# A change to a kernel

A Trainium2 kernel in raw Bass. Each change is traced through the code before it is run; then its result is given, and at the end why.

## The inputs

From the reference program:

~~~python
D_MODEL = 2048
BATCH = 1
SEQ = 256
DEPTH = 2
CHUNK = 64
N_A = max(1, DEPTH // 2)
N_B = DEPTH - N_A
EPS = 1e-6
PLE_DIM = 256
D_FF = 4 * D_MODEL
SSM_EXPAND = 2
D_INNER = SSM_EXPAND * D_MODEL
SSM_HEADDIM = 64
SSM_HEADS = D_INNER // SSM_HEADDIM
SSM_GROUPS = 8
SSM_STATE = 128
CONV_W = 4
GN = SSM_GROUPS * SSM_STATE
CONV_DIM = D_INNER + 2 * GN
IN_PROJ_DIM = D_INNER + CONV_DIM + SSM_HEADS
MLA_HEADS = 16
QK_NOPE = 128
QK_ROPE = 64
QK_HEAD = QK_NOPE + QK_ROPE
V_HEAD = 128
Q_LORA = 512
KV_LORA = 512
ROPE_THETA = 10000.0
Q_BLOCK = 128
kernel_name = 'yoco_mamba2_mla_hybrid'
~~~

The reference program's inputs, by name, type and shape:

~~~text
x: float32 [1, 256, 2048]
p: float32 [2, 1, 256, 256]
positions: int32 [1, 256]
ln_mix: float32 [2, 2048]
ln_mlp: float32 [2, 2048]
mlp_w1: float32 [2, 2048, 8192]
mlp_w2: float32 [2, 8192, 2048]
ple_norm: float32 [2, 2048]
ple_gate_w: float32 [2, 2048, 2048]
ple_proj_w: float32 [2, 256, 2048]
ssm_in_w: float32 [1, 2048, 10304]
ssm_conv_w: float32 [1, 4, 6144]
ssm_conv_b: float32 [1, 6144]
ssm_dt_bias: float32 [1, 64]
ssm_a_log: float32 [1, 64]
ssm_d: float32 [1, 64]
ssm_norm: float32 [1, 4096]
ssm_out_w: float32 [1, 4096, 2048]
kv_in_norm: float32 [2048]
w_dkv: float32 [2048, 512]
ckv_norm: float32 [512]
w_kr: float32 [2048, 64]
w_uk: float32 [512, 2048]
w_uv: float32 [512, 2048]
k_nope_norm: float32 [128]
k_rope_norm: float32 [64]
w_dq: float32 [1, 2048, 512]
cq_norm: float32 [1, 512]
w_uq: float32 [1, 512, 3072]
q_nope_norm: float32 [1, 128]
q_rope_norm: float32 [1, 64]
mla_out_w: float32 [1, 2048, 2048]
~~~

## The kernel

This version passes the check below. Parts that the changes do not touch are left out, as marked.

~~~python
import math
from contextlib import ExitStack
from itertools import chain
import numpy as np
import concourse.bass as bass
from concourse import mybir
F32, F32R, BF16, I32 = mybir.dt.float32, mybir.dt.float32r, mybir.dt.bfloat16, mybir.dt.int32
ALU, ACT, AX = mybir.AluOpType, mybir.ActivationFunctionType, mybir.AxisListType
P = 128
TOK, NT = 256, 2
D = 2048
KT = D // P
# ... lines 13 to 15 left out
D_INNER, HEADS, HDIM, GROUPS, STATE, CONV_W = 2 * D, 64, 64, 8, 128, 4
GW = D_INNER // GROUPS
# ... lines 18 to 20 left out
COL_Z, COL_X, COL_B = 0, D_INNER, 2 * D_INNER
# ... lines 22 to 28 left out
NB = D // 512
RAW, SPL = 8, 4
# ... lines 31 to 42 left out
BLOCKS = (4, 4, 3, 3, 3, 3)
X_PAIR, Z_PAIR = "BBABAB", "AABABA"
# ... lines 45 to 49 left out
OUT_TAIL = [[(sum(BLOCKS) + 4 * m + n, "BA"[n % 2]) for n in range(NB)] for m in range(3)]
# ... lines 51 to 55 left out
class Walk:
    def __init__(self, eng):
        self.eng, self.k, self.busy = eng, {}, {}
    def at(self, name, k, div=1):
        return k // div
    def tick(self, name):
        k = self.k.get(name, 0)
        self.k[name] = k + 1
        return k
    def now(self, name, less=0):
        return self.at(name, self.k.get(name, 0) - less)
    def skip(self, name, n=1):
        self.k[name] = self.k.get(name, 0) + n
def trunk_kernel(nc, x, p, positions, ln_mix, ln_mlp, mlp_w1, mlp_w2, ple_norm, ple_gate_w, ple_proj_w,
# ... lines 70 to 73 left out
    with ctx:
        def sb(name, shape, dt=F32):
            return ctx.enter_context(nc.sbuf_tensor(name, shape, dt))
        def sem(name):
            return ctx.enter_context(nc.semaphore(name))
        NH = NT * QUAD
        h = sb("h", [P, NT, D])
        xa_both = sb("xa", [P, KT, 2, TOK], F32R)
        xa = xa_both[:, :, 0], xa_both[:, :, 1]
        ya = sb("ya_hi", [P, KT, TOK], F32R), sb("ya_lo", [P, KT, TOK], F32R)
# ... lines 84 to 88 left out
        pt = sb("pt_hi", [P, 2, TOK], F32R), sb("pt_lo", [P, 2, TOK], F32R)
# ... lines 90 to 92 left out
        vt = sb("vt", [P, 4 * P])
# ... lines 94 to 96 left out
        ssq, rstd = sb("ssq", [P, 6, NT, NB]), sb("rstd", [P, 6, NT])
        power, rstd_sq = sb("power", [P, 7, 16]), sb("rstd_sq", [P, 2, NT])
        r_sb, sq_sb, tmp = sb("r_sb", [P, NT, 512]), sb("sq_sb", [P, NT, 512]), sb("tmp", [P, 4, TOK])
# ... lines 100 to 103 left out
        at = [0]
# ... lines 105 to 114 left out
        bct = part(2, GROUPS, TOK)
        late = at[0]
        dec_all = part(NT * GH * P)
        dec = [dec_all[:, b * GH * P:(b + 1) * GH * P].rearrange("p (h l) -> p h l", h=GH) for b in range(NT)]
        shifted = part(NT, 512)
        xdt = shifted.rearrange("p t (h d) -> p t h d", h=GH)
        sz = part(NT, 512)
        bg, cbd = part(2, TOK), part(NT, P)
        cbo = [half[:, 10, 0:P] for half in ya]
# ... lines 124 to 129 stand in the diff
        xw = tmp[:, 0:2, :].rearrange("p a b -> p (a b)").rearrange("p (a b) -> p a b", a=GH)
        carried = tmp[:, 2:4, :].rearrange("p a b -> p (a b)").rearrange("p (a b) -> p a b", a=GH)
        at[0] = 0
        vrows, pos_f, freq = part(4, P), part(NT), part(HALF)
        ang, turns = part(NT, HALF), part(NT, HALF)
        at[0] = late
        pad = [part(NT, HEADS) for _ in range(4)]
        at[0] = 0
        prj, p_sb = part(NT, D), part(NT, PLE)
        at[0] = 0
# ... lines 140 to 150 left out
        krow_t = prob_t[0:ROPE, 0:TOK]
        ksq = sqf[:, :, 0:512]
        table = [part(NT, HALF) for _ in range(4)]
        acc_a, acc_b = [ctx.enter_context(nc.psum_tensor(f"acc_{n}", [P, 2, 512], F32)) for n in "ab"]
        bank = [acc_a[:, 0], acc_a[:, 1], acc_b[:, 0], acc_b[:, 1]]
        tp = ctx.enter_context(nc.psum_tensor("tp", [P, 4, TOK], F32))
        mid_both = ctx.enter_context(nc.psum_tensor("mid", [P, 2, 512], F32))
        mid = [mid_both[:, 0], mid_both[:, 1]]
        acc = {"A": bank[0:2], "B": bank[2:4], "M": mid}
        tflat = tp[:, :, :].rearrange("p a b -> p (a b)")
        ttok = tflat.rearrange("p (t n) -> p t n", t=NT)
        tbank = tflat[:, 0:512]
        halves = {"A": acc_a[:, :, :], "B": acc_b[:, :, :], "M": mid_both[:, :, :],
# ... lines 164 to 174 left out
        s_x = [None] + [sem(f"x_in{n}") for n in range(1, NB)]
        S = {n: sem(n) for n in (
            "hi",
            "lo",
            "used",
            "ahi",
            "act",
# ... lines 182 to 259 left out
        taps_t = vt[:, V_CONV:V_CONV + 5 * CONV_TILES].rearrange("p (k c) -> p k c", k=CONV_W + 1)
        in_w, out_w = ssm_in_w[0], ssm_out_w[0]
        def c512(start):
            return slice(start, start + 512)
        def row_tiles(weight):
            return weight.rearrange("(r p) n -> p r n", p=P)
# ... lines 266 to 268 left out
        def _(sp):
            w = Walk(sp)
            def load(view, dst=lambda v: v):
                g = w.tick("G")
# ... lines 273 to 288 stand in the diff
            sp.dma_start(vrows[0:ln_mix.shape[0] * KT, 0], ln_mix.rearrange("l (a b) -> (l a) b", b=P))\
                .then_inc(S["mix"], 16)
            for k in range(KT // 2):
                first_chunk(k)
                if k in (2, 4):
                    blk = k // 2 + 1
                    sp.dma_start(h[:, :, c512(512 * blk)], x_in[:, :, c512(512 * blk)]).then_inc(s_x[blk], 16)
            for n, v in enumerate((ssm_dt_bias[0], ssm_a_log[0], ssm_d[0], q_rope_norm[0], k_rope_norm)):
                sp.dma_start(bc[:, n], v.partition_broadcast(P)).then_inc(S["loads"], 16)
            sp.dma_start(pos_i[:, :], positions[0].rearrange("(t p) -> p t", p=P),
                         allow_slow_non_contiguous=True).then_inc(S["loads"], 16)
# ... lines 300 to 327 stand in the diff
                for q in range(3):
                    for j in range(1, 4):
                        unit(up, c512(q * D + 512 * j))
                    for n in range(NB):
                        unit(down, c512(512 * n), q * KT)
                    unit(up, c512(q * D + D))
                for j in range(1, 4):
                    unit(up, c512(3 * D + 512 * j))
                for n in range(NB):
                    unit(down, c512(512 * n), 3 * KT)
            def gates(layer):
                v = row_tiles(ple_proj_w[layer])
                for n in range(NB):
                    load(v[:, :, c512(512 * n)])
                for n in range(NB):
                    unit(ple_gate_w[layer], c512(512 * n))
            mlp(0)
            gates(0)
            unit(w_dq[0], c512(0))
            load(row_tiles(w_kr), narrow)
            unit(w_dkv, c512(0))
            uq, uk, uv = row_tiles(w_uq[0]), row_tiles(w_uk), row_tiles(w_uv)
            def q_heads(i):
                for col, cols in ((0, 512), (512, Q2)):
                    for k in range(2):
                        load(uq[:, 2 * k:2 * k + 2, i * (QUAD * QH) + col:i * (QUAD * QH) + col + cols],
                             lambda v, cols=cols: v[:, :, 0:cols])
            def kv_heads(i):
                for v in (uk, uv):
                    for k in range(2):
                        load(v[:, 2 * k:2 * k + 2, c512(i * 512)])
            wo = row_tiles(mla_out_w[0])
            def out_rows(tiles, blocks):
                for n in blocks:
                    for k in tiles:
# ... lines 363 to 379 left out
            for n in range(NB - 1):
                sp.wait_ge(S["hadd"], done + n)
                sp.dma_start(o[:, :, c512(512 * n)], h[:, :, c512(512 * n)]).then_inc(S["outd"], 16)
            for n, (t, a, b) in enumerate(LAST_PIECES):
                cols = slice(D - 512 + a, D - 512 + b)
                sp.wait_ge(S["hadd"], done + NB - 1 + n)
                sp.dma_start(o[:, t, cols], h[:, t, cols]).then_inc(S["outd"], 16)
            sp.wait_ge(S["outd"], 16 * (NB + 1))
        @block.gpsimd
        def _(pool):
            w = Walk(pool)
            def own(ins):
                ins.then_inc(S["po"], 1)
                w.tick("po")
                pool.wait_ge(S["po"], w.now("po"))
# ... lines 395 to 427 left out
            taps = ssm_conv_w[0].rearrange("k (a b) -> (k a) b", b=P)
# ... lines 429 to 438 left out
            def stream_root(n):
                pool.wait_ge(S["sums"], (n + 1) * NB)
# ... lines 441 to 449 left out
            pool.wait_ge(S["vt"], 2)
# ... lines 451 to 453 left out
            for i in range(GROUPS):
# ... lines 455 to 458 left out
                pool.wait_ge(S["tm"], i + NB + 1)
                pool.tensor_copy(bg, bct[:, :, i:i + 1, :].rearrange("p a o t -> p (a o) t"))
                pool.tensor_copy(hqg, hq[:, :, i * GH:(i + 1) * GH])
                pool.tensor_copy(gng, vt[:, V_SSM + 4 * i:V_SSM + 4 * i + 4]).then_inc(S["gp"], 1)
                pool.wait_ge(S["ys"], i + 1)
                root(ysum, GW, yroot).then_inc(S["yr"], 1)
# ... lines 465 to 487 left out
        def _(act):
# ... lines 489 to 504 left out
            def unit(jobs=None, halves=8, cols=512, gains=None):
                before = w.k.get("G", 0)
                for n in range(halves):
                    if gains is None:
                        split(cols)
                    else:
                        split_gained(gains + 2 * n)
                    for job in (jobs or {}).get(n, ()):
                        job(before)
            def take(dst, pair, signal, func=ACT.Copy, n=None, late=0, root=None):
                def job(before):
                    act.wait_ge(S["used"], w.at("G", before + late))
                    for t in range(NT):
                        scale = 1.0 if n is None else rstd[:, n, t:t + 1]
                        last = act.activation(dst(t), acc[pair][t][:, 0:dst(t).free_size()], func, scale=scale)
                    w.tick(signal)
                    last.then_inc(S[signal], 1)
                return job
            def act_hi(dst, src=None, event=None):
                def job(before=None):
                    name = event or "tm"
                    act.wait_ge(S[name], w.at(name, w.tick(name) + 1))
                    w.tick("ahi")
                    act.activation(dst, tmp[:, :, :] if src is None else src, ACT.Copy)\
                        .then_inc(S["ahi"], 1)
                return job
            def squares(src, dst, signal):
# ... lines 532 to 537 left out
                last.then_inc(S[signal], 1)
            def sums(n, blk, event="hadd"):
                def job(before=None):
                    if event == "hadd":
                        act.wait_ge(S["hadd"], w.at("hadd", w.tick("hadd") + 1))
                    squares(lambda t: h[:, t, c512(512 * blk)], lambda t: ssq[:, n, t, blk:blk + 1], "sums")
                return job
            def tiles(dst, blk):
                return dst[0][:, 4 * blk:4 * blk + 4]
            for m in range(2):
                cols = slice(TOK * m, TOK * m + TOK)
                act.dma_start(h[:, :, cols], x_in[:, :, cols]).then_inc(s_x0[m], 16)
            act.dma_start(h[:, :, c512(512)], x_in[:, :, c512(512)]).then_inc(s_x[1], 16)
            act.wait_ge(S["warm"], 1)
            act.activation(junk[:, 0, 0:16], power[:, 0], ACT.Copy)
            def take_narrow(dst, pair, late=1):
                def job(before):
                    act.wait_ge(S["used"], before + late)
                    src = acc[pair][0][0:HEADS, 0:TOK] if pair else dt_psum
                    act.activation(dst, src, ACT.Copy).then_inc(S["nt"], 1)
# ... lines 558 to 571 left out
            def rows_out(pair):
                return take(lambda t: r_sb[:, t], pair, "xr", n=0)
            def conv_first(taps):
                def job(before=None):
                    act.wait_ge(S["Tc"], w.at("Tc", w.tick("Tc") + 1))
                    for j in range(4):
                        last = act.activation(tmp[:, j], tp[:, j], ACT.Identity,
                                              scale=taps[:, CONV_W - 1, j:j + 1],
                                              bias=taps[:, CONV_W, j:j + 1])
                    w.tick("c0")
                    last.then_inc(S["c0"], 1)
                return job
            def conv_silu(dst, src=None):
                def job(before=None):
                    act.wait_ge(S["cv"], w.at("cv", w.tick("cv") + 1))
                    w.tick("si")
                    act.activation(dst, tmp[:, :, :] if src is None else src, ACT.Silu).then_inc(S["si"], 1)
# ... lines 589 to 598 stand in the diff
                    .then_inc(S["cst"], 1)
                act.wait_ge(S["cst"], 1)
                for t in range(NT):
                    act.dma_start(cs_dram[t].rearrange("(h l) -> h l", l=P), cs_t[:, t]).then_inc(S["cs_out"], 16)
            def decays(before=None):
# ... lines 604 to 606 left out
            def cb_between(before=None):
                act.wait_ge(S["Tcb"], w.at("Tcb", w.tick("Tcb") + 1))
                w.tick("off")
                act.activation(cbo[0], tflat[:, P:2 * P], ACT.Copy)
                act.wait_ge(S["xd"], w.at("xd", w.tick("xd") + 1))
                act.activation(xw_parts[0], xw.rearrange("p h d -> p (h d)"), ACT.Copy).then_inc(S["off"], 1)
# ... lines 613 to 620 stand in the diff
            def x_sums(blk):
                def job(before=None):
                    for arrived in s_x0 if blk == 0 else (s_x[blk],):
                        act.wait_ge(arrived, 16)
                    sums(0, blk, None)()
                return job
            def first_hi(blk):
                return act_hi(tiles(xa, blk), first_tmp[blk])
            def half_hi(m):
                return act_hi(xa[0][:, 2 * m:2 * m + 2], tmp[:, 2 * m:2 * m + 2])
# ... lines 631 to 634 left out
            for n in range(4):
# ... lines 636 to 640 left out
                    late_silu = jobs[7]
                    jobs = {1: [rope_sines], 2: [take_narrow(dt_t, None, 0)], 3: jobs[3], 5: [softplus], 6: jobs[5]}
                if n == 1:
                    jobs[2] = late_silu
# ... lines 645 to 670 stand in the diff
                    def second_term(before):
                        act.wait_ge(S["used"], before)
                        for m, half in enumerate((pp[0] + "M", "T" + pp[1])[j % 2]):
                            w.tick("r")
                            act.activation(k_t[:, 2 * m:2 * m + 2], halves[half][:, :, TOK:2 * TOK], ACT.Copy)                                .then_inc(S["r"], 1)
                    return {3: [second_term], 5: [act_hi(tiles(ya, j), q_t, "sq")]}
# ... lines 677 to 682 left out
                w.skip("hadd", 3 * NB)
# ... lines 684 to 686 left out
                for j in range(3):
                    jobs = {5: [sums(n + 1, j), act_hi(tiles(xa, j))]}
                    if j == 2:
                        jobs[0] = [act_hi(pt[0][:, :, :], tp[:, 0:2, :], "Tp")]
                    unit(jobs)
            def gates(layer, pp):
                n = 2 + 3 * layer
                def product(j):
                    return take(lambda t: prj[:, t, c512(512 * j)], (pp[0], "M", pp[1], "M")[j], "pj", late=j + 1)
                def gate(j):
                    take_gate = take(lambda t: r_sb[:, t], pp[j % 2], "gs", ACT.Sigmoid, n)
                    def job(before):
                        if layer and j:
                            act.wait_ge(S["hadd"], w.at("hadd", w.tick("hadd") + 1))
                        take_gate(before)
# ... lines 702 to 704 left out
                unit({3: [product(0)]}, halves=4)
# ... lines 706 to 728 left out
            def take_c(dst, pair, col):
                def job(before):
                    act.wait_ge(S["rs"], 4)
                    if pair:
                        take(dst, pair, "ev", n=3)(before)
                        act.wait_ge(S["ev"], w.now("ev"))
                    else:
                        act.wait_ge(S["Tn"], 2)
                        for t in range(NT):
                            last = act.activation(dst(t), tbank[:, t * ROPE:(t + 1) * ROPE], ACT.Copy,
                                                  scale=rstd[:, 3, t:t + 1])
                        last.then_inc(S["kt"], 1)
                        act.wait_ge(S["kt"], 1)
                    squares(dst, lambda t: small[:, col + t:col + t + 1], "csq")
# ... lines 743 to 760 left out
            def squared(dst, src, sums_read):
                act.wait_ge(S["ev"], w.now("ev"))
# ... lines 763 to 781 left out
            def copied(dst, gain):
                act.wait_ge(S["Tq"], w.at("Tq", w.tick("Tq") + 1))
                w.tick("qt")
                act.activation(dst, tp[:, :, :], ACT.Copy, scale=gain).then_inc(S["qt"], 1)
# ... lines 786 to 939 left out
        def _(dve):
            w = Walk(dve)
            def own(ins):
                ins.then_inc(S["dv"], 1)
                w.tick("dv")
                dve.wait_ge(S["dv"], w.now("dv"))
            def on(event, n=None):
                dve.wait_ge(S[event], w.at(event, w.tick(event) + 1))
            def signal(ins, event):
                w.tick(event)
                ins.then_inc(S[event], 1)
            def rest(cols=512):
                g = w.tick("G")
                dve.wait_ge(S["hi"], w.at("G", g + 1))
                dve.tensor_tensor(w_lo[:, g % SPL, :, 0:cols], raw[:, g % RAW, :, 0:cols],
                                  w_hi[:, g % SPL, :, 0:cols].bitcast(F32), ALU.subtract).then_inc(S["lo"], 1)
            def rest_gained(col):
                g = w.tick("G")
                dve.wait_ge(S["hi"], w.at("G", g + 1))
                for k in range(2):
                    last = dve.scalar_tensor_tensor(w_lo[:, g % SPL, k], raw[:, g % RAW, k], vt[:, col + k:col + k + 1],
                                                    w_hi[:, g % SPL, k].bitcast(F32), ALU.mult, ALU.subtract)
                last.then_inc(S["lo"], 1)
            def unit(jobs=None, halves=8, cols=512, gains=None):
                before = w.k.get("G", 0)
                for n in range(halves):
                    if gains is None:
                        rest(cols)
                    else:
                        rest_gained(gains + 2 * n)
                    for job in (jobs or {}).get(n, ()):
                        job(before)
            def tiles(dst, blk):
                return dst[0][:, 4 * blk:4 * blk + 4], dst[1][:, 4 * blk:4 * blk + 4]
            def lo(dst, src=None):
                def job(before=None):
                    on("ahi")
                    signal(dve.tensor_tensor(dst[1], tmp[:, :, :] if src is None else src,
                                             dst[0].bitcast(F32), ALU.subtract), "act")
                return job
# ... lines 980 to 986 stand in the diff
                return job
            def add_scaled(pair, blk, layer):
                def job(before):
                    dve.wait_ge(S["used"], w.at("G", before))
                    for t in range(NT):
                        v = h[:, t, c512(512 * blk)]
                        last = dve.scalar_tensor_tensor(v, acc[pair][t][:, :], rstd_sq[:, layer, t:t + 1], v,
                                                        ALU.mult, ALU.add)
                    signal(last, "hadd")
                return job
            def add(pair, blk, late=0):
                def job(before):
                    dve.wait_ge(S["used"], w.at("G", before + late))
                    for t in range(NT):
                        v = h[:, t, c512(512 * blk)]
                        last = dve.tensor_tensor(v, acc[pair][t][:, :], v, ALU.add)
                    signal(last, "hadd")
                return job
            on("Tv")
            dve.tensor_copy(vt[:, V_MIX:V_MLP], mix_psum[:, 0:V_MLP - V_MIX]).then_inc(S["vt"], 1)
            dve.wait_ge(S["vt"], 1)
            def other_rows(before):
                on("Tv")
                for n, cols in enumerate(V_ROWS):
                    skip = V_MLP if n == 0 else 0
                    last = dve.tensor_copy(vt[:, P * n + skip:P * n + cols], rows_psum[:, P * n + skip:P * n + cols])
                last.then_inc(S["vt"], 1)
                dve.wait_ge(S["vt"], 2)
            def first_gain(blk):
                on("Th")
                if blk == NB - 1:
                    dve.wait_ge(S["act"], 2)
                for m, psum in enumerate(first_psum[blk]):
                    g = vt[:, V_MIX + 4 * blk + 2 * m:V_MIX + 4 * blk + 2 * m + 2]
# ... lines 1021 to 1033 left out
            def blocks(*steps):
# ... lines 1035 to 1083 left out
            def conv_taps(taps, lags):
                def job(before=None):
                    if lags[0] == 1:
                        on("c0")
                    for d in lags:
                        for j in range(4):
                            v = tmp[:, j, d:TOK]
                            last = dve.scalar_tensor_tensor(v, tp[:, j, 0:TOK - d],
                                                            taps[:, CONV_W - 1 - d, j:j + 1], v,
                                                            ALU.mult, ALU.add)
                        if d < lags[-1]:
                            own(last)
                    if lags[-1] == CONV_W - 1:
                        signal(last, "cv")
                    else:
                        own(last)
                return job
            def heads(v, kind):
                return hqg[:, kind].unsqueeze(2).to_broadcast([P, GH, HDIM])
            def parameters(before=None):
                on("gp")
            def exponents(before=None):
# ... lines 1106 to 1109 left out
                                                 ALU.subtract, ALU.max)
                signal(last, "sg")
            def horner_step(n):
                tap = tap_rows[n].unsqueeze(1).to_broadcast([P, NT, 512])
                def job(before=None):
# ... lines 1115 to 1124 stand in the diff
                        last = dve.tensor_tensor(horner, horner, shifted, ALU.add)
                    if n < CONV_W - 1:
                        signal(last, "hz")
                        return
                    own(last)
                    for m, row in enumerate(bias_rows):
                        v = horner[:, :, TOK * m:TOK * m + TOK]
                        last = dve.tensor_tensor(v, v, row.unsqueeze(1).to_broadcast([P, NT, TOK]), ALU.add)
                    signal(last, "cv")
                return job
            def x_dt(before=None):
                on("si")
# ... lines 1137 to 1141 left out
                signal(dve.tensor_tensor(xw, xdt[:, 0], heads(xw, WGT), ALU.mult), "xd")
            def decay_cb(before=None):
                on("off")
# ... lines 1145 to 1149 left out
                on("ex")
                for b in range(NT):
                    v = cbd[:, b].unsqueeze(1).to_broadcast([P, GH, P])
                    last = dve.tensor_tensor(dec[b], v, dec[b], ALU.mult)
                signal(last, "mm")
            def y_gate(before=None):
                on("Ty")
# ... lines 1157 to 1162 left out
                on("sz")
                signal(dve.tensor_tensor(sq_sb[:, :, :], sq_sb[:, :, :], sz, ALU.mult), "yg")
            def y_norm(before=None):
                on("yr")
                for t in range(NT):
# ... lines 1168 to 1176 stand in the diff
            half_gain(0)
            unit({0: [blocks((half_lo, 0), (half_gain, 1))], 1: [blocks((half_lo, 1), (first_gain, 1))],
                  2: [blocks((first_lo, 1), (first_gain, 2))], 3: [blocks((first_lo, 2))],
                  4: [blocks((first_gain, 3))], 5: [blocks((first_lo, 3)), other_rows]})
            rest()
            for n in range(4):
                taps = static[:, :, 4 * n:4 * n + 4]
                jobs = {6: [conv_taps(taps, (1, 2, 3))]}
                if n == 0:
                    late_taps = [conv_taps(taps, (2,))], [conv_taps(taps, (3,))]
                    jobs = {1: [rope_angles], 3: [dt_row], 5: [dt_log], 7: [conv_taps(taps, (1,))]}
                if n == 1:
                    jobs[0], jobs[1] = late_taps
                    jobs[2] = [dt_sums]
                unit(jobs)
# ... lines 1192 to 1217 stand in the diff
                  5: [adds[2][0]], 7: [gain(V_MLP), adds[2][1]]})
            def mlp(layer, pp, first):
                def middle(j):
                    def square(before):
                        for m, half in enumerate((pp[0] + "M", "T" + pp[1])[j % 2]):
                            on("r")
                            v = k_t[:, 2 * m:2 * m + 2]
                            signal(dve.tensor_tensor(v, halves[half][:, :, 0:TOK], v, ALU.add), "u")
                        dve.wait_ge(S["u"], w.now("u"))
                        signal(dve.scalar_tensor_tensor(q_t, k_t, 0.0, k_t, ALU.max, ALU.mult), "sq")
                    return {3: [square], 5: [lo(tiles(ya, j), q_t)]}
# ... lines 1229 to 1238 left out
                for j in range(3):
                    jobs = {3: [add_scaled(pp[j % 2], j, layer)], 5: [gain(V_PLE + 16 * layer + 4 * j)], 6: [lo(tiles(xa, j))]}
                    if j == 2:
                        jobs[0] = [lo((pt[0][:, :, :], pt[1][:, :, :]), tp[:, 0:2, :])]
                    unit(jobs)
            def gates(layer, pp):
                def gated(j):
                    def job(before):
                        on("gs")
                        if j == 0:
                            dve.wait_ge(S["pj"], 4 * layer + 4)
                        own(dve.tensor_tensor(r_sb[:, :, :], r_sb[:, :, :], prj[:, :, c512(512 * j)], ALU.mult))
                        v = h[:, :, c512(512 * j)]
                        signal(dve.tensor_tensor(v, v, r_sb[:, :, :], ALU.add), "hadd")
# ... lines 1253 to 1263 left out
                else:
                    for t, a, b in LAST_PIECES:
                        on("gs")
                        cols = slice(D - 512 + a, D - 512 + b)
# ... lines 1268 to 1480 left out
                  3: [gain(V_MLP + 16)], 4: [lo(tiles(xa, 0)), lambda before: out_add("B", 1, 61)],
                  5: [gain(V_MLP + 20)], 6: [lo(tiles(xa, 1)), lambda before: out_add("A", 2, 63)]}, halves=7)
# ... lines 1483 to 1486 left out
        def _(pe):
# ... lines 1488 to 1496 left out
            def on(event):
                pe.wait_ge(S[event], w.at(event + "'", w.tick(event + "'") + 1))
            def half_chunk(x, tile, pair, first, last, cols=512):
                g = w.tick("G")
                pe.wait_ge(S["lo"], w.at("G", g + 1))
# ... lines 1502 to 1516 left out
            def narrow_chunk(x, dst):
                g = w.tick("G")
                pe.wait_ge(S["lo"], g + 1)
# ... lines 1520 to 1532 left out
            def unit(x, pair, event, jobs=None, need=None):
                hold(pair, event)
                for n in range(8):
                    if need and n % 2 == 0:
                        pe.wait_ge(S["act"], w.at("act", need[n // 2]))
                    chunk(x, 2 * n, pair, n == 0, n == 7)
                    for job in (jobs or {}).get(n, ()):
                        job()
# ... lines 1541 to 1551 left out
                def job():
                    if updates:
                        pe.wait_ge(S["hadd"], updates)
                    if scaled:
                        hold_scaled()
                    else:
                        hold("T", "act")
                    flip(lambda j, t: h[:, t, 512 * blk + P * j:512 * blk + P * j + P], feature, 4, NT)\
                        .then_inc(S["Th"], 1)
# ... lines 1561 to 1579 left out
            def turn_last_x():
                pe.wait_ge(S["tm"], 2)
# ... lines 1582 to 1584 left out
            def turn_rows_of_weights():
                pe.wait_ge(S["tm"], 3)
# ... lines 1587 to 1600 left out
            for n in range(8):
# ... lines 1602 to 1606 left out
                pe.wait_ge(S["lo"], g + 1)
# ... lines 1608 to 1636 left out
            def c_b():
# ... lines 1638 to 1640 left out
                pe.matmul(tflat[:, TOK:TOK + P], bg[:, 0, P:TOK], bg[:, 1, P:TOK], start=True, stop=True)\
                    .then_inc(S["Tcb"], 1)
            def y_products():
# ... lines 1644 to 1651 left out
            def turn_y():
                on("yn")
                w.skip("tm")
                hold("T", "act")
                flip(lambda j, t: sq_sb[:, t, P * j:P * j + P], feature, 4, NT).then_inc(S["Tyt"], 1)
            def out_piece(blocks, jobs):
                for m, (u, pair) in enumerate(blocks):
                    g, n = divmod(u, NB)
                    if n == 0:
                        pe.wait_ge(S["act"], NB + 2 + g)
                    hold(pair, "hadd")
                    for k in range(2):
                        chunk(ya, 4 * (g % 2) + 2 * k, pair, k == 0, k == 1)
                        for job in jobs.get(2 * m + k, ()):
                            job()
            pe.wait_ge(S["setup"], 2)
            pe.wait_ge(S["vt"], 2)
            for n in range(3):
                jobs = {1: [turn_rows]}
                if n == 0:
                    jobs = {0: [lambda: turn_narrow(dt_t, "dt_x")], 3: [turn_rows]}
                else:
                    jobs[0] = [(cumulative, turn_cumulative)[n - 1]]
# ... lines 1675 to 1689 stand in the diff
            def needs(posted):
                return [w.k["act"] - posted + 1 + n for n in range(4)]
            def mlp(layer, pp, turns, posted):
                def up(j, jobs=None, need=None):
                    for n in range(8):
# ... lines 1695 to 1697 left out
                        pe.wait_ge(S["lo"], g + 1)
                        for f in range(4):
# ... lines 1700 to 1702 left out
                            dst = halves[half][:, f % 2]
# ... lines 1704 to 1707 left out
                        for f in range(4):
                            dst = halves[(pp[0] + "M", "T" + pp[1])[j % 2][f // 2]][:, f % 2]
                            for k in range(2):
                                mm = pe.matmul(dst[:, 0:TOK], w_lo[:, g % SPL, k, P * f:P * f + P],
                                               xa_both[:, 2 * n + k, 0], start=False, stop=n == 7 and k == 1)
                        mm.then_inc(S["used"], 1)
                        for job in (jobs or {}).get(n, ()):
# ... lines 1715 to 1745 left out
                if layer:
# ... lines 1747 to 1750 left out
                    pe.wait_ge(S["lo"], g + 2)
                    for t, a, b in LAST_PIECES:
                        rows, dst = slice(t * P, t * P + P), acc[pp[1]][t][:, a:b]
                        for k in range(4):
                            xh, xl = xa[0][:, 12 + k, rows], xa[1][:, 12 + k, rows]
                            slot = (g + k // 2) % SPL
# ... lines 1757 to 1773 left out
                def job():
                    src = (r_sb, sq_sb)[n]
                    pe.wait_ge(S["cn"], 2 * n + 1)
                    if n:
                        w.skip("act")
                        hold("T", "act")
                    else:
                        hold_scaled()
                    flip(lambda j, t: src[:, t, P * j:P * j + P], feature, 4, NT).then_inc(S["Th"], 1)
# ... lines 1783 to 1846 left out
            def weigh(i, j):
                if j == 0:
                    pe.wait_ge(S["ev"], ev_heads + 4 * i + 4)
                pe.wait_ge(S["ptc"], w.now("ptc"))
# ... lines 1851 to 1923 left out
~~~

## The check

Each version is built for the chip and then run in the instruction-level simulator with its race detector on. The run must end, and the outputs must be finite and agree with the reference within bounds. A version can fail by a data race, a semaphore race, a deadlock, NaN or inf, wrong values, a read of memory that it has not written, or a refusal by the build. The simulator fills memory that was never written with NaN and refuses most reads of bytes that still belong to an earlier tile.

## Change 1, to the kernel above

~~~diff
--- before.py
+++ after.py
@@ -124,6 +124,7 @@
         xw_parts = [half[:, 8:10].rearrange("p a t -> p (a t)") for half in ya]
         tap_rows = [rows[:, n:n + 512] for rows in over_ya for n in (0, 512)]
         bias_rows = [rows[:, 1024:1280] for rows in over_ya]
+        y_scaled = sz.rearrange("p t n -> p (t n)").rearrange("p (a b) -> p a b", a=4)
         horner = tmp[:, :, :].rearrange("p (t a) n -> p t (a n)", t=NT)
         hqg, gng, ysum, yroot = part(10, GH), part(4), part(NT), part(NT)
         y4 = sq_sb[:, :, :].rearrange("p t (h d) -> p t h d", h=GH)
@@ -273,16 +274,37 @@
                 if g >= RAW:
                     sp.wait_ge(S["lo"], w.at("G", g - RAW + 1))
                 sp.dma_start(dst(raw[:, g % RAW]), view).then_inc(s_raw[g % RAW], 16)
-            def unit(weight, cols, r0=0):
+            def unit(weight, cols, r0=0, jobs=None):
                 v = row_tiles(weight)
                 for k in range(KT // 2):
                     load(v[:, r0 + 2 * k:r0 + 2 * k + 2, cols])
-            def out_blocks_in(blocks):
+                    for job in (jobs or {}).get(k, ()):
+                        job()
+            def out_blocks_in(blocks, jobs=None):
                 v = row_tiles(out_w)
-                for u, _ in blocks:
+                for m, (u, _) in enumerate(blocks):
                     g, n = divmod(u, NB)
                     for k in range(2):
                         load(v[:, 4 * g + 2 * k:4 * g + 2 * k + 2, c512(512 * n)])
+                        for job in (jobs or {}).get(2 * m + k, ()):
+                            job()
+            def shift():
+                sp.wait_ge(S["hz"], w.tick("hz") + 1)
+                for a, b in ((0, 112), (112, P - 1)):
+                    sp.dma_start(shifted[a + 1:b + 1], horner[a:b]).then_inc(S["sh"], 16)
+                sp.dma_start(shifted[0:1, 1], horner[P - 1:P, 0]).then_inc(S["sh"], 16)
+            def conv_rows(g):
+                def job():
+                    sp.wait_ge(S["cv"], 4 + g)
+                    cols = slice(GW * g, GW * g + GW)
+                    for n in range(CONV_W):
+                        sp.dma_start(tap_rows[n], ssm_conv_w[0][n, cols].partition_broadcast(P))\
+                            .then_inc(S["taps"], 16)
+                    for n in range(2):
+                        cols = slice(GW * g + TOK * n, GW * g + TOK * n + TOK)
+                        sp.dma_start(bias_rows[n], ssm_conv_b[0][cols].partition_broadcast(P))\
+                            .then_inc(S["taps"], 16)
+                return job
             first = row_tiles(in_w)
             def first_chunk(k):
                 load(first[:, 2 * k:2 * k + 2, c512(COL_B)])
@@ -300,28 +322,22 @@
             load(row_tiles(in_w)[:, :, COL_DT:COL_DT + HEADS], narrow)
             for n in range(1, 4):
                 unit(in_w, c512(COL_B + 512 * n))
-            def x_and_z(g):
-                unit(in_w, c512(COL_X + GW * g))
-                v = row_tiles(in_w)
-                for k in range(KT // 2):
-                    load(v[:, 2 * k:2 * k + 2, c512(COL_Z + GW * g)])
-                    if k == 3:
-                        sp.wait_ge(S["cv"], 4 + g)
-                        cols = slice(GW * g, GW * g + GW)
-                        for n in range(CONV_W):
-                            sp.dma_start(tap_rows[n], ssm_conv_w[0][n, cols].partition_broadcast(P))\
-                                .then_inc(S["taps"], 16)
-                        for n in range(2):
-                            cols = slice(GW * g + TOK * n, GW * g + TOK * n + TOK)
-                            sp.dma_start(bias_rows[n], ssm_conv_b[0][cols].partition_broadcast(P))\
-                                .then_inc(S["taps"], 16)
-            for g in range(2):
-                x_and_z(g)
+            unit(in_w, c512(COL_X))
+            unit(in_w, c512(COL_Z), jobs={3: [conv_rows(0)]})
+            unit(in_w, c512(COL_X + GW), jobs={5: [shift], 7: [shift]})
+            unit(in_w, c512(COL_Z + GW), jobs={1: [shift], 3: [conv_rows(1)]})
             for r, blocks in enumerate(OUT_ROUNDS):
-                out_blocks_in(blocks)
-                x_and_z(r + 2)
-            for blocks in OUT_TAIL:
-                out_blocks_in(blocks)
+                x_cols, z_cols = c512(COL_X + GW * (r + 2)), c512(COL_Z + GW * (r + 2))
+                if len(blocks) == 4:
+                    out_blocks_in(blocks, {5: [shift], 7: [shift]})
+                    unit(in_w, x_cols, jobs={1: [shift]})
+                else:
+                    out_blocks_in(blocks, {5: [shift]})
+                    unit(in_w, x_cols, jobs={1: [shift], 3: [shift]})
+                unit(in_w, z_cols, jobs={3: [conv_rows(r + 2)]})
+            out_blocks_in(OUT_TAIL[0], {5: [shift], 7: [shift]})
+            out_blocks_in(OUT_TAIL[1], {1: [shift]})
+            out_blocks_in(OUT_TAIL[2])
             def mlp(layer):
                 up, down = mlp_w1[layer], mlp_w2[layer]
                 unit(up, c512(0))
@@ -589,10 +605,6 @@
                 return job
             def x_silu(before=None):
                 conv_silu(r_sb[:, :, :], horner)()
-            def shift(before=None):
-                act.wait_ge(S["hz"], w.at("hz", w.tick("hz") + 1))
-                act.dma_start(shifted[1:P], horner[0:P - 1]).then_inc(S["sh"], 16)
-                act.dma_start(shifted[0:1, 1], horner[P - 1:P, 0]).then_inc(S["sh"], 16)
             def cumulative_out(before):
                 act.wait_ge(S["Tcst"], 1)
                 act.activation(cs_t, tflat[0:HEADS, 0:TOK].rearrange("p (t l) -> p t l", t=NT), ACT.Copy)\
@@ -613,8 +625,13 @@
             def y_sums(before=None):
                 act.wait_ge(S["yg"], w.at("yg", w.tick("yg") + 1))
                 squares(lambda t: sq_sb[:, t], lambda t: ysum[:, t:t + 1], "ys")
-            def gate_z(pair):
-                return take(lambda t: sz[:, t], pair, "sz", func=ACT.Silu, n=0)
+            def gate_z(pair, g):
+                silu = take(lambda t: sz[:, t], pair, "sz", func=ACT.Silu, n=0)
+                def job(before):
+                    if g:
+                        act.wait_ge(S["act"], NB + 1 + g)
+                    silu(before)
+                return job
             def conv_jobs(pair, taps, dst):
                 return {3: [rows_out(pair)], 5: [conv_first(taps)], 7: [conv_silu(dst)]}
             static = taps_t[:, :, D_INNER // P:]
@@ -645,26 +662,21 @@
                 if n == 2:
                     jobs[4] = [cumulative_out]
                 unit(jobs)
-            unit({3: [rows_out("B")], 5: [shift], 7: [shift]})
-            unit({1: [shift], 3: [gate_z("A")], 4: [x_silu, decays], 6: [cb_between]})
-            unit({1: [y_sums], 3: [rows_out("B")], 6: [act_hi(tiles(ya, 0))]})
+            unit({4: [rows_out("B")]})
+            unit({3: [gate_z("A", 0)], 4: [x_silu], 5: [decays], 7: [cb_between]})
+            unit({4: [y_sums, rows_out("B")]})
             for r in range(GROUPS - 2):
                 z_before = ("A" + Z_PAIR)[r]
-                if BLOCKS[r] == 4:
-                    if r == 0:
-                        unit({0: [shift], 2: [shift], 3: [gate_z(z_before)], 5: [shift], 7: [x_silu, decays]})
-                    else:
-                        unit({0: [shift], 2: [shift], 3: [gate_z(z_before)], 5: [x_silu], 6: [decays]})
-                    unit({1 if r == 0 else 0: [cb_between], 7: [y_sums]})
-                    unit({3: [act_hi(tiles(ya, (r + 1) % 2))], 4: [rows_out(X_PAIR[r])], 6: [shift]})
+                if r == 0:
+                    unit({1: [act_hi(tiles(ya, 0), y_scaled)], 3: [gate_z(z_before, 1)], 4: [x_silu]})
                 else:
-                    unit({0: [shift], 2: [shift], 3: [gate_z(z_before)], 5: [x_silu]}, halves=6)
-                    unit({0: [decays], 2: [cb_between]})
-                    unit({0: [y_sums], 3: [act_hi(tiles(ya, (r + 1) % 2))], 4: [rows_out(X_PAIR[r])], 6: [shift]})
-            unit({0: [shift], 2: [shift], 3: [gate_z("A")], 5: [x_silu], 6: [decays]})
+                    unit({3: [gate_z(z_before, r + 1)], 5: [x_silu]}, halves=2 * BLOCKS[r])
+                unit({2: [decays], 4: [cb_between]})
+                unit({2: [y_sums], 4: [rows_out(X_PAIR[r])], 6: [act_hi(tiles(ya, (r + 1) % 2), y_scaled)]})
+            unit({3: [gate_z("A", GROUPS - 1)], 4: [decays], 5: [x_silu]})
             unit({0: [cb_between], 5: [y_sums]})
             w.skip("hadd", 4 * (GROUPS - 1))
-            unit({0: [act_hi(tiles(ya, 1))], 7: [sums(1, 0), act_hi(tiles(xa, 0))]})
+            unit({0: [act_hi(tiles(ya, 1), y_scaled)], 7: [sums(1, 0), act_hi(tiles(xa, 0))]})
             def mlp(layer, pp, first):
                 n = 1 + 3 * layer
                 def middle(j):
@@ -980,7 +992,7 @@
             def gain(col, event="Th"):
                 def job(before=None):
                     on(event)
-                    g = gng if col is None else vt[:, col:col + 4]
+                    g = vt[:, col:col + 4]
                     dve.wait_ge(S["act"], w.now("act"))
                     signal(dve.tensor_tensor(tmp[:, :, :], tp[:, :, :],
                                              g.unsqueeze(2).to_broadcast([P, 4, TOK]), ALU.mult), "tm")
@@ -1115,10 +1127,9 @@
                     if n == 0:
                         on("xr")
                         dve.wait_ge(S["taps"], 16 * (CONV_W + 2) * (w.tick("taps") + 1))
-                        dve.wait_ge(S["act"], w.now("act"))
                         dve.memset(shifted[0:1, 0], 0.0)
                     else:
-                        dve.wait_ge(S["sh"], 32 * (w.tick("sh") + 1))
+                        dve.wait_ge(S["sh"], 48 * (w.tick("sh") + 1))
                     last = dve.tensor_tensor(horner, r_sb[:, :, :], tap, ALU.mult)
                     if n:
                         own(last)
@@ -1168,9 +1179,11 @@
                     last = dve.tensor_scalar(sq_sb[:, t], sq_sb[:, t], yroot[:, t:t + 1], None, ALU.mult)
                 signal(last, "yn")
             def y_gain(before=None):
-                gain(None, "Tyt")()
+                on("Tyt")
+                signal(dve.tensor_tensor(y_scaled, tp[:, :, :], gng.unsqueeze(2).to_broadcast([P, 4, TOK]), ALU.mult),
+                       "tm")
             def y_lo(slot):
-                return lo(tiles(ya, slot))
+                return lo(tiles(ya, slot), y_scaled)
             def before_out(job, back=8):
                 return lambda before: job(before - back)
             static = taps_t[:, :, D_INNER // P:]
@@ -1192,26 +1205,23 @@
             w.skip("xr", 4)
             w.skip("si", 4)
             j0, j1, j2, j3 = (horner_step(n) for n in range(CONV_W))
-            unit({4: [j0], 6: [j1]})
-            unit({0: [j2], 1: [parameters, exponents], 3: [j3], 5: [x_dt], 6: [decay_cb]})
-            unit({1: [y_gate], 3: [y_norm], 6: [y_gain, y_lo(0)], 7: [j0]})
+            unit({5: [j0], 7: [j1]})
+            unit({0: [parameters, exponents], 1: [j2], 3: [j3], 5: [x_dt], 7: [decay_cb]})
+            unit({3: [y_gate], 5: [j0, y_norm], 7: [j1]})
             for r, blocks in enumerate(OUT_ROUNDS):
                 adds = [add(pair, u % NB, 2 * m + 2) for m, (u, pair) in enumerate(blocks)]
-                if len(blocks) == 4:
-                    if r == 0:
-                        unit({1: [j1], 2: [parameters, exponents], 4: [j2], 5: [adds[0]], 6: [j3], 7: [adds[1]]})
-                    else:
-                        unit({1: [j2], 2: [parameters, exponents], 4: [j3], 5: [adds[0]], 6: [x_dt], 7: [adds[1]]})
-                    unit({0: [x_dt] if r == 0 else [], 1: [before_out(adds[2]), decay_cb], 3: [before_out(adds[3])],
-                          5: [y_gate]})
-                    unit({0: [y_norm], 2: [y_gain], 3: [y_lo((r + 1) % 2)], 5: [j0], 7: [j1]})
+                late = 2 * len(blocks)
+                if r == 0:
+                    unit({0: [y_gain], 1: [j2], 2: [y_lo(0)], 3: [j3], 5: [adds[0]], 7: [adds[1]]})
+                elif len(blocks) == 4:
+                    unit({1: [j2], 3: [j3], 5: [adds[0]], 7: [adds[1]]})
                 else:
-                    unit({1: [j2], 2: [parameters, exponents], 4: [j3], 5: [adds[0]]}, halves=6)
-                    unit({0: [x_dt], 1: [before_out(adds[1], 6), decay_cb], 3: [before_out(adds[2], 6)],
-                          7: [y_gate]})
-                    unit({1: [y_norm], 3: [y_gain], 4: [y_lo((r + 1) % 2)], 5: [j0], 7: [j1]})
+                    unit({1: [j2], 3: [j3], 5: [adds[0]]}, halves=6)
+                unit({0: [parameters, exponents], 1: [before_out(adds[-2], late)], 2: [x_dt],
+                      3: [before_out(adds[-1], late)], 4: [decay_cb]})
+                unit({1: [y_gate], 3: [y_norm], 5: [j0], 6: [y_gain], 7: [y_lo((r + 1) % 2), j1]})
             adds = [[add(pair, u % NB, 2 * m + 2) for m, (u, pair) in enumerate(blocks)] for blocks in OUT_TAIL]
-            unit({1: [j2], 2: [parameters, exponents], 4: [j3], 5: [adds[0][0]], 6: [x_dt], 7: [adds[0][1]]})
+            unit({0: [parameters, exponents], 1: [j2], 3: [j3], 5: [adds[0][0]], 6: [x_dt], 7: [adds[0][1]]})
             unit({1: [before_out(adds[0][2]), decay_cb], 3: [before_out(adds[0][3])], 4: [y_gate],
                   5: [adds[1][0]], 6: [y_norm], 7: [adds[1][1], y_gain]})
             unit({0: [y_lo(1)], 1: [before_out(adds[1][2])], 3: [before_out(adds[1][3])],
@@ -1675,15 +1685,12 @@
                 unit(xa, "AB"[n % 2], "xr", jobs)
             unit(xa, "B", "xr", {1: [turn_rows]})
             unit(xa, "A", "sz")
-            unit(xa, "B", "xr", {1: [c_b], 5: [y_products]})
-            unit(xa, "A", "sz", {2: [turn_y]})
+            unit(xa, "B", "xr", {3: [c_b], 7: [y_products]})
+            unit(xa, "A", "sz", {5: [turn_y]})
             for r, blocks in enumerate(OUT_ROUNDS):
-                out_piece(blocks, {5 if r == 0 else 4: [c_b]})
-                if len(blocks) == 4:
-                    unit(xa, X_PAIR[r], "xr", {1 if r == 0 else 0: [y_products], 6: [turn_y]})
-                else:
-                    unit(xa, X_PAIR[r], "xr", {2: [y_products], 7: [turn_y]})
-                unit(xa, Z_PAIR[r], "sz")
+                out_piece(blocks, {4: [c_b]})
+                unit(xa, X_PAIR[r], "xr", {4: [y_products]})
+                unit(xa, Z_PAIR[r], "sz", {2: [turn_y]})
             out_piece(OUT_TAIL[0], {4: [c_b]})
             out_piece(OUT_TAIL[1], {0: [y_products], 4: [turn_y]})
             out_piece(OUT_TAIL[2], {3: [turn_h(0, 29)], 6: [turn_h(1, 30)]})
~~~

### Trace

**Step 1. Hunks in order.**
- Views: `y_scaled` is a [P,4,256] view of `sz`.
- SP: `unit` and `out_blocks_in` take jobs. `shift` moves to SP as three DMAs (semaphores `hz`, `sh`), and `conv_rows` replaces the block inside `x_and_z`.
- SP schedule: shifts are placed by chunk index.
- ACT: `shift` removed; `gate_z` gains a wait on `act`; job positions change; `act_hi` for y reads `y_scaled`.
- DVE: `gain` loses its `None` form; `horner_step` loses the `act` wait and expects 48 per shift; `y_gain` and `y_lo` use `y_scaled`; positions change.
- PE: `c_b`, `y_products`, `turn_y` positions change.

**Step 2. Shift count and shape.** `((0, 112), (112, P - 1))` writes `shifted[1:113]` and `shifted[113:128]`, then row 0 of tile 1. With the memset of `shifted[0:1, 0]`, every byte is covered. Three DMAs of 16 give 48, matching `48 * (w.tick("sh") + 1)`. Calls: 3 before the rounds, 3 in each of 6 rounds, 3 in the tail, so 24 = 8 groups × 3 steps that signal `hz`. DMAs share `sh`, but only the full total is waited for, and the next shift needs an `hz` from a step that already waited for it. No early pass is possible.

**Step 3. Can SP stall ahead of a load that DVE needs?** Number the chunks X0 0–7, Z0 8–15, X1 16–23, Z1 24–31, O0 32–39, X2 40–47. DVE runs j0 after rest 13, j1 after 15, j2 after 17, j3 after 19. SP shifts come after loads 21, 23 and 25. Load 21 needs `lo` 14, which rest 13 gives just before j0, so the waited job is always behind data already loaded. `conv_rows(0)` follows load 11 and waits `cv` 4, signalled at chunk 6; j0 at 13 needs those taps, already issued.

Middle trip: group 1 has j0 at 29, j1 at 31, j2 at 33; shifts follow loads 37, 39, 41. With three blocks, the lag of 8 from Z5, Z7, O1 lands on O5, X1, X3, as written. Tail: 5 and 7 of the first piece, 1 of the second. The lag is exactly 8 everywhere, so this queue makes no cycle.

**Step 4. Removed wait in j0.** `dve.wait_ge(S["act"], w.now("act"))` kept `horner` (that is, `tmp`) from overwriting what `lo` still read. Who reads `tmp` now? `y_gain` writes `y_scaled` and `y_lo` reads it, so neither touches `tmp`. The others include `x_silu`, `xw` and `carried`. `xw` is copied by `cb_between`, which signals `off`, and `decay_cb` waits for it. For the rest, j0 does `on("xr")`; ACT runs `y_sums`, which waits `yg`, before `rows_out` (`4: [y_sums, rows_out("B")]`, later positions 2 then 4). ACT is strict FIFO in the Trainium skill's account, so `xr` implies `y_gate` finished. For group 0 the last `conv_silu` precedes `rows_out` on ACT. This chain carries the removed wait's job. The memset of `shifted` and the shift writes follow `y_gate`, hence `Ty`, so readers of `xdt` before that are done.

**Step 5. Is `sz` overwritten too early?** `y_gate` reads `sz`, then `y_gain` writes it after `Tyt`; the same DVE chain through `yn` and PE separates them. ACT's `act_hi` waits `tm`; `y_lo` waits `ahi`. The next writer is `gate_z`, behind `act.wait_ge(S["act"], NB + 1 + g)`. PE's `act` wait `NB + 2 + g` for group g puts group 0's `y_lo` at 6. For g=1 the wait is 6; for g=7 it is 12, group 6's `y_lo`. Exactly the right count.

Does that wait deadlock? r=0: `act_hi` O0 position 1, `gate_z` position 3, DVE `y_gain` 0 and `y_lo` 2. ACT split 35 needs chunk 31 used, which precedes O0; PE may sit at O0's start until `act` 6, and `y_lo` needs only rest 34. For later rounds `y_lo` is in Z position 7, before O. It drains.

Arena: `prj` and `p_sb` take 4608 words from 0. `sz` starts after `bct` (4096) plus `dec_all` (2048) and `shifted` (1024), at 7168 or above. The longer life meets neither.

**Step 6. One Z unit by hand, r≥1.** DVE y_gate 1; ACT `y_sums` 2; pool root; DVE `y_norm` 3; PE `turn_y` waiting from position 2. DVE's rest 3 needs ACT's split of a slot freed by the chunk before Z, so it arrives. Then ACT `rows_out` 4, DVE j0 5 (taps from SP position 3), `y_gain` 6, ACT `act_hi` 6, DVE rest 7, `y_lo`, j1. j1 needs the shift after load O5, whose `lo` need is Z5. No backward edge.

In Z1 the order is `[j0, y_norm]`; `turn_y` waits at 5 and `y_gain` falls to O0 position 0, `act_hi` to 1, `y_lo` to 2. Fine too.

**Step 7. The X unit.** DVE `parameters` 0 needs `gp`; pool copies after `tm` i+5, group i−1's `y_gain`, already in Z (or O0). ACT `decays` 2 follows `exponents` 0; `x_dt` 2 needs `si` from O position 4 or 5, which needs j3 at O3. `cb_between` 4 needs `xd` and `Tcb` from O4; `decay_cb` 4 needs `off`; `y_products` 4 needs `mm`. PE's first X chunk may wait for the add at X1, its first Z chunk for the one at X3; DVE's rest X3 needs only O7 used. `before_out(adds[-1], late)` uses 8 or 6, matching the block size. The bodies of `hold`, `c_b` and `y_products` are left out; their order on PE is unchanged, so counted waits stay aligned.

**Step 8. `ya` slots.** In round r the slot last held group r−1, whose last block is 4r−1. Blocks done after rounds 1 to 5 are 8, 11, 14, 17, 20, against 4, 8, 12, 16, 20 needed. ACT's `rows_out` waits `used` for every chunk before Z and precedes `act_hi` at 6, so PE has read them. Tail: `act_hi` is in the third piece, after `y_sums`, whose `yg` depends on `y_products` after the first piece.

**Step 9. Tail and operands.** DVE: parameters 0, j2 1, j3 3, x_dt 6; ACT: gate_z 3, decays 4, x_silu 5; `cb_between` is next piece 0 and `decay_cb` 1. Order holds. `y_gain` takes `tp` from PSUM as its one PSUM tensor input and writes fp32 SBUF; `gng` is unchanged by the pool until `tm`.

**Step 10. Weighing.** The riskiest new access is `y_scaled` over `sz`, closed by `act.wait_ge(S["act"], NB + 1 + g)`; the next is j0 without its wait, closed by `on("xr")`. The shift placement keeps a lag of 8 throughout. Unseen bodies leave some doubt. The forecast is that the version passes.

Verdict before the run: it passes the check (chance of passing: 83 in 100).

### Result

The version passed the check.

## Why change 1 passed

A near version failed with a semaphore race:

~~~text
SemaphoreRace: DVE (I-6086) waits for semaphore $154 sh >= 32, which can be met by SP (I-173) (incremented it to 16), SP (I-174) (incremented it to 32) and also by SP (I-174) (incremented it to 32), SP (I-175) (incremented it to 48): on hardware the wait may pass after either.
~~~

From that version to this one:

~~~diff
--- before.py
+++ after.py
@@ -1130,5 +1130,5 @@
                         dve.memset(shifted[0:1, 0], 0.0)
                     else:
-                        dve.wait_ge(S["sh"], 32 * (w.tick("sh") + 1))
+                        dve.wait_ge(S["sh"], 48 * (w.tick("sh") + 1))
                     last = dve.tensor_tensor(horner, r_sb[:, :, :], tap, ALU.mult)
                     if n:
~~~

The weak place is the count on `sh`. The new `shift` on SP issues three DMAs: the loop over `((0, 112), (112, P - 1))` gives two, and `shifted[0:1, 1]` is the third. Each carries `.then_inc(S["sh"], 16)`, so a shift adds 48. The removed ACT `shift` issued two and added 32. The line that keeps step `n` from reading `shifted` half filled is `dve.wait_ge(S["sh"], 48 * (w.tick("sh") + 1))`.

The near version differs only there, with 32. Its message says that `sh >= 32` can be met by I-173 with I-174, or by I-174 with I-175. Any two of the three amounts reach 32, so one slice of `shifted` may still be missing.

The rule stands in the DMA page: completion is not in issue order, and only the full increment says that all the data landed. With 48 all three must finish. The shared semaphore stays safe because the next `shift` waits for an `hz` that DVE signals only after its earlier `sh` wait. There are 24 shifts, 3 + 6 × 3 + 3, and 24 waits, 8 groups × 3. What the near version would do on a chip is not run.

The trace in hindsight. Two wordings are loose. Step 2 says that the next shift needs an `hz` from a step that already waited on `sh`; `j0` has no `sh` wait of its own, and there the wait of the previous group's `j3`, earlier in DVE's program order, does that work. In step 7 the chunk O7 exists only in rounds of four blocks; in rounds of three it is O5. Step 2 decided it: it counted three DMAs of 16, matched them to 48, and found 24 shifts. That is the count the near version gets wrong.

Recounted and correct: the lag of 8 loads in step 3 (13 to 21, 29 to 37), the `act` values 6 and 12 in step 5, and the block totals 8, 11, 14, 17, 20 in step 8.

Step 4 on `xdt` readers, step 7 on `hold`, `c_b` and `y_products`, and step 5 on the arena rest partly on left-out lines. The pass settles those doubts for the simulator only; it settles nothing about the chip.

To carry over. When a transfer is split into more DMAs on one semaphore, recount the increments per round and check that every wait asks for the full total, and that the next round's increments are ordered after that wait or after the increments that it counts.
